# A change to a kernel

A Trainium2 kernel in raw Bass. Each change is traced through the code before it is run; then its result is given, and at the end why.

## The inputs

From the reference program:

~~~python
D_MODEL = 2048
BATCH = 1
SEQ = 512
DEPTH = 1
CHUNK = 64
D_MIX = D_MODEL
ATTN_WIDTH = D_MIX // 2
SSD_WIDTH = D_MIX - ATTN_WIDTH
ATTN_HEAD_DIM = 128
ATTN_Q_HEADS = ATTN_WIDTH // ATTN_HEAD_DIM
ATTN_KV_HEADS = 2
ROPE_THETA = 500000.0
ROPE_PARTIAL_DIV = 4
IDX_HEADS = 16
IDX_HEAD_DIM = 64
IDX_TOPK_MAX = 256
Q_BLOCK = 128
SSD_HEAD_DIM = 64
SSD_HEADS = SSD_WIDTH // SSD_HEAD_DIM
SSD_GROUPS = 4
SSD_HEADS_PER_GROUP = SSD_HEADS // SSD_GROUPS
SSD_STATE = 128
SSD_CONV = 4
SSD_CHUNK = CHUNK
SSD_XBC_WIDTH = SSD_WIDTH + 2 * SSD_GROUPS * SSD_STATE
DEEPNORM_ALPHA = (2.0 * DEPTH) ** 0.25
DEEPNORM_BETA = (8.0 * DEPTH) ** -0.25
LN_EPS = 1e-5
RMS_EPS = 1e-5
IN_WIDTHS = (
    ATTN_Q_HEADS * ATTN_HEAD_DIM,
    ATTN_KV_HEADS * ATTN_HEAD_DIM,
    ATTN_KV_HEADS * ATTN_HEAD_DIM,
    ATTN_WIDTH,
    IDX_HEADS * IDX_HEAD_DIM,
    IDX_HEAD_DIM,
    IDX_HEADS,
    SSD_WIDTH,
    SSD_XBC_WIDTH,
    SSD_HEADS,
)
IN_TOTAL = sum(IN_WIDTHS)
VALUE_COL = 2
def setup_inputs(seed=0):
    out = dict(first_inputs(seed))
    for name, value in second_inputs(seed + 1).items():
        if name != "x":
            out[name + "_2"] = value
    return out
def setup_inputs(seed=0):
    import zlib
    import numpy as np
    out = dict(_drawn_inputs(seed))
    spreads = {}
    factors = {'conv_b': 7.585,
     'ln_b': 3.834,
     'norm1_g_2': 5.291,
     'gm_norm_g_2': 8.0,
     'gm_bs_2': 4.269,
     'q_norm_g_2': 8.0,
     'k_norm_g_2': 8.0,
     'out_norm_g_2': 6.091,
     'norm2_g_2': 4.954,
     'b_group_2': 8.0,
     'b_route_2': 8.0}
    for name, (base, spread) in spreads.items():
        noise = np.random.default_rng([zlib.crc32(name.encode()), seed]).standard_normal(out[name].shape)
        drawn = base * np.exp(spread * noise) if base else spread * noise
        out[name] = __import__('jax').numpy.asarray(drawn.astype(out[name].dtype))
    for name, factor in factors.items():
        out[name] = (out[name] * factor).astype(out[name].dtype)
    return out
~~~

## The kernel

This version passes the check below. Parts that the changes do not touch are left out, as marked.

~~~python
import concourse.bass as bass
from concourse import mybir
from contextlib import ExitStack
import numpy as np
F32 = mybir.dt.float32
I32 = mybir.dt.int32
ALU = mybir.AluOpType
ACT = mybir.ActivationFunctionType
AX = mybir.AxisListType
P = 128
S = 512
D = 2048
TT = S // P
KD = D // P
# ... lines 15 to 30 left out
C_Q, C_K, C_ZA, C_QI, C_KI, C_Z, C_XBC, C_DT = 0, 1024, 1536, 2560, 3584, 3664, 4688, 6736
# ... lines 32 to 87 left out
def program(nc, a, out):
    ctx = ExitStack()
    with ctx:
# ... lines 91 to 97 left out
        RX = sb("RX", [P, 8192])
        RH = sb("RH", [P, 8192])
        RM = sb("RM", [P, 8192])
        RW = sb("RW", [P, 8192])
        RA = sb("RA", [P, 10240])
# ... lines 103 to 107 left out
        X = RX[:, :].rearrange("p (k t) -> p k t", k=KD)
        H = RH[:, :].rearrange("p (t d) -> p t d", t=TT)
        Hx = RH[:, :].rearrange("p (t k q) -> p t k q", t=TT, k=KD)
        M = RM[:, :].rearrange("p (k t) -> p k t", k=KD)
        W = RW[:, :].rearrange("p (s k n) -> p s k n", s=4, k=8)
        macc = RG[:, 0:2048]
        macc_halves = macc.rearrange("p (h c) -> p h c", h=2)
        mring = RG[:, 2048:6144].rearrange("p (s n) -> p s n", s=2)
        xs = RH[:, 0:4096].rearrange("p (t e) -> p t e", t=TT)
        bfm = RH[:, 4096:6144].rearrange("p (g t) -> p g t", g=SG)
        cfm = RH[:, 6144:8192].rearrange("p (g t) -> p g t", g=SG)
        btm = RA[:, 0:2048].rearrange("p (t e) -> p t e", t=TT)
        SL = RA[:, 2048:4096].rearrange("p (s t) -> p s t", s=4)
        CV = RA[:, 4096:5120].rearrange("p (s t) -> p s t", s=2)
        RAWS = [RA[:, b:b + 2048].rearrange("p (s t) -> p s t", s=4) for b in (5120, 7168)]
        sums_x = [RM[:, 2048 * n:2048 * n + 2048].rearrange("p (k t) -> p k t", k=8) for n in range(4)]
# ... lines 124 to 129 stand in the diff
        Hst = RA[:, 6144:7168]
        Dm = RA[:, 7168:8192].rearrange("p (s r l) -> p s r l", s=2, r=SR)
        Mt = [RA[:, b:b + 512].rearrange("p (r l) -> p r l", r=SR) for b in (8192, 8704, 9344)]
        sqj = RA[:, 7680:7936]
        Zk = RM[:, 4096:8192].rearrange("p (k t e) -> p t k e", k=8, t=TT)
        qT = RH[:, 0:4096].rearrange("p (h t) -> p h t", h=QH)
        qiT = RH[:, 4096:8192].rearrange("p (h t) -> p h t", h=QH)
        kT = RA[:, 0:1024].rearrange("p (h t) -> p h t", h=KVH)
        kiT = sb("kiT", [P, S])[:, :]
        V = RA[:, 1536:2560].rearrange("p (t e) -> p t e", t=TT)
        BIAS = [RA[:, 3072:3200], RA[:, 3200:3456], RA[:, 9216:9600], RA[:, 2560:3072]]
        R = [RA[:, b:b + 512] for b in (3584, 4096, 7680, 8192)]
        Pb = [RA[:, b:b + 1024].rearrange("p (h n) -> p h n", h=2) for b in (4608, 5632)]
# ... lines 143 to 154 left out
        T2 = RA[:, 4096:6144].rearrange("p (t e) -> p t e", t=TT)
        V2 = RA[:, 6144:8192].rearrange("p (t e) -> p t e", t=TT)
        SQ = RA[:, 8192:10240].rearrange("p (t e) -> p t e", t=TT)
        qT2 = RM[:, 0:2048].rearrange("p (h t) -> p h t", h=4)
        kT2 = RM[:, 2048:4096].rearrange("p (h t) -> p h t", h=4)
        Y = RM[:, 4096:8192].rearrange("p (t e) -> p t e", t=TT)
        yT = RM[:, 0:4096].rearrange("p (k t) -> p k t", k=8)
# ... lines 162 to 170 left out
        homes = [RX[:, 0:4096], RX[:, 4096:8192], RG[:, 0:4096], RW[:, 0:4096], RW[:, 4096:8192], RM[:, 0:4096], RM[:, 4096:8192], RH[:, 0:4096], RH[:, 4096:8192]]
# ... lines 172 to 186 left out
        XP = RM[:, 4096:8192].rearrange("p (k t) -> p k t", k=8)
        XS = [RA[:, b:b + 1024].rearrange("p (j t) -> p j t", j=8) for b in (6144, 8704)]
        XNs = [RA[:, 0:2048], RA[:, 4096:6144], RM[:, 4096:6144], RM[:, 6144:8192]]
# ... lines 190 to 286 left out
        slot_w_d = nc.dram_tensor("slot_w_d", (P, NOVER + 2), F32, kind="Internal").ap()
        w_in, w_out, w_in2, w_out2 = a["w_in"][0], a["w_out"][0], a["w_in_2"][0], a["w_out_2"][0]
        chunks = [("xbc", w_in, C_XBC + 512 * i, 512, 16, False) for i in range(4)]
        chunks += [("small", w_in, None, 96, 16, True)]
        chunks += [("z", w_in, C_Z + 512 * i, 512, 16, True) for i in range(2)]
        chunks += [("qi", w_in, C_QI + 512 * i, 512, 16, True) for i in range(2)]
        chunks += [("q", w_in, C_Q + 512 * i, 512, 16, True) for i in range(2)]
        chunks += [("kv", w_in, C_K, 512, 16, True)]
        chunks += [("za", w_in, C_ZA + 512 * i, 512, 16, False) for i in range(2)]
        chunks += [("out", w_out, 512 * i, 512, 16, True) for i in range(4)]
        chunks += [(k, w_in2, c, 512, 16, True) for k, c in (("q2", 1024), ("k2", 1536), ("v2", 2048), ("va", 512), ("ua", 0))]
        chunks += [("out2", w_out2, 512 * i, 512, 8, True) for i in range(4)]
        first = {}
# ... lines 300 to 306 stand in the diff
            return [(h, n) for h in range(kk // 8) for n in range(1 if kind == "small" else 2)]
        def releases(c):
            return [(1, 1), (0, 1), (0, 0), (1, 0)] if c in FAST else quarters(c)
        def loading(c, slots):
            order = quarters(c)
            if c in FAST or len(order) == len({h for h, _ in order}):
                return order
            return [(h, n if slots[2 * h] < slots[2 * h + 1] else 1 - n) for h, n in order]
        loads, load_of, release_of = [], {}, {}
        landed = [0, 0, 0, 0]
        slots_in_turn = [0, 1, 2, 3]
        for c, ch in enumerate(chunks):
            for q in loading(c, slots_in_turn[len(loads):len(loads) + len(quarters(c))]):
                s = slots_in_turn[len(loads)]
                landed[s] += 32 if ch[0] in ("small", "out2") else 16
                load_of[c, q] = (s, landed[s])
                loads.append((c, q))
            for q in releases(c):
                release_of[c, q] = len(slots_in_turn) - 3
                slots_in_turn.append(load_of[c, q][0])
        last_release = [max(release_of[x] for x in loads if load_of[x][0] == s) for s in range(4)]
# ... lines 328 to 334 stand in the diff
            at = 8 * (1 - h) if c in FAST_OUT else 8 * h
            return act[:, at:at + 8, 256 * tokens:256 * tokens + 256]
        def z_part(c, tokens, columns):
            at = 4 * (c - Z_AT) + 2 * columns
            return Zk[:, 2 * tokens:2 * tokens + 2, at:at + 2, :]
        def both_quarters(c, h, k):
            lo, hi = load_of[c, (h, 0)][0], load_of[c, (h, 1)][0]
            return W[:, lo:hi + 1:hi - lo, k, :]
        def quarter(c, q):
            return W[:, load_of[c, q][0], :, :]
        use, times = {}, [0] * 8
        def plan(key, b):
            use[key] = (b, times[b])
            times[b] += 1
        aux = [0]
        def plan_aux(key):
            plan(key, 4 + aux[0] % 4)
            aux[0] += 1
        def posts(c):
            kind = chunks[c][0]
            i = c - first[kind]
            if kind == "xbc":
                return [("T", c, j) for j in range(4)] if i < 3 else []
            if kind in ("q", "qi", "q2", "k2"):
                return [("T", c, j) for j in range(4)]
            return []
        MODS_IN_TURNS = {8: 1, 10: 1, 12: 2, 14: 1}
# ... lines 362 to 373 stand in the diff
            return Z_AT + t // KD, t % KD
        CUM_AT, ROWS_AT, KI_AT = at_step(3), at_step(5), at_step(6)
        FRONT_AT = {at_step(SSD_FIRST + 2 * i): i for i in range(16)}
        BACK_AT = {at_step(SSD_FIRST + 2 + 2 * i): i for i in range(16)}
        GATED_AT = (first["qi"] + 1, 1)
        STAGES = [list(range(0, 18)), list(range(18, 27))]
        IX_AT = first["q"]
# ... lines 381 to 387 stand in the diff
        HALVES = [(g, i, hh) for g in range(KVH) for i in range(TT) for hh in range(2)]
        LOGITS_AT, TURN_AT, PV_AT = {}, {}, {}
        t = 4
        for u, (g, i, hh) in enumerate(HALVES):
            LOGITS_AT[t] = u
            for f in range(i // 2 + 1):
                TURN_AT[t + 2 + f] = (u, f)
            PV_AT[t + 3 + i // 2] = u
            t += 1 + i // 2
        KV_AT = att_step(3)
        SB_AT = first["va"]
        SCORES_AT, LOGA_AT, SUMS_AT, HEAD_AT, SPATIAL_AT = {1: 0, 7: 1, 13: 2, 19: 3}, {5: 0, 11: 1, 17: 2, 24: 3}, {7: 0, 13: 1, 19: 2, 26: 3}, {11: 0, 18: 1, 23: 2, 30: 3}, 31
        GATED2_AT = (first["out2"], 3)
        FOLD_AT = (first["out2"] + 1, 6)
        TURN_ROWS_AT = {(first["out2"] + 2, 2 + n): (2 * n, 2 * n + 1) for n in range(4)}
        LAST2 = first["out2"] + 3
        WS_TURN_AT = 9
        CHOOSE_AT = [(IX_AT + 1, kt) for kt in (3, 4, 7, 8, 9, 10, 11)] + [(IX_AT + 2, kt) for kt in (1, 2, 3, 7, 8, 9, 10, 11, 13)]
        for kt in range(KD):
            plan_aux(("xT", kt))
        plan_aux("pack")
        def plan_inside(c):
            for kt in range(KD):
                if (c, kt) in MODSUM_AT:
                    plan_aux(("mod", MODSUM_AT[c, kt]))
# ... lines 413 to 415 left out
                if (c, kt) in POST_AT:
                    for k in posts(POST_AT[c, kt]):
# ... lines 418 to 425 left out
                if (c, kt) == KI_AT:
                    plan_aux(("T", first["small"], 0))
# ... lines 428 to 438 left out
                if (c, kt) == KV_AT:
                    for j in range(KVH):
                        plan_aux(("T", first["kv"], j))
# ... lines 442 to 469 left out
        for n, stage in enumerate(STAGES):
            for c in stage:
                for x in range(TT):
                    if (c, x) in MODSUM_TILE:
                        plan_aux(("mod", MODSUM_TILE[c, x]))
                if c in FAST:
                    for name, _, _, b in SEVEN:
                        plan(("P", c, name), (b + 2 * (FAST.index(c) % 2)) % 4)
# ... lines 478 to 483 left out
                if c > stage[0] and c != IX_AT and c - 1 not in POST_AT.values():
# ... lines 485 to 488 left out
            if n == 0:
                for tt in range(TT):
                    for q in range(4):
                        plan_aux(("hT", tt, q))
            if n == 1:
                plan("LT", 7)
                for tt in range(TT):
                    for q in range(2):
                        plan(("hS", tt, q), 4 + (2 * tt + q) % 3)
                for x in range(2):
                    plan(("LTT", x), 4 + x)
                plan("rank", 6)
                plan("slots0", 5)
                plan("slots", 6)
# ... lines 503 to 510 stand in the diff
        def filled(eng, key):
            b, n = use[key]
            eng.wait_ge(bank_full[b], n + 1)
            return ps[b]
        def freed(key):
            b, n = use[key]
            return bank_free[b], n + 1
        small_landed = sem("small_landed")
        x_landed = sem("x_landed")
        slot_free = sem("slot_free")
        w_landed = [sem(f"w_landed{i}") for i in range(4)]
        mod_landed = [sem("mod_landed0"), sem("mod_landed1")]
        mod_used = sem("mod_used")
# ... lines 524 to 526 left out
        LAST_OUT, FIRST_IN = first["out"] + 3, first["q2"]
# ... lines 528 to 548 left out
        def _(sp):
# ... lines 550 to 586 left out
            for c, q in loads:
                kind, w, col, width, kk, _ = chunks[c]
# ... lines 589 to 599 left out
                elif kind == "out2":
# ... lines 601 to 607 left out
                if (c, q) == (first["out2"] + 1, (0, 1)):
                    filled(sp, ("P", first["ua"], 3))
                    for m in range(0, 4):
                        expert_piece(m)
                if (c, q) == (first["out2"] + 2, (0, 1)):
# ... lines 613 to 672 left out
        def _(pool):
# ... lines 674 to 712 left out
            def gather(w, index):
                pool.indirect_dma_start(out=xg[w], out_offset=None, in_=xn2_rows, in_offset=bass.IndirectOffsetOnAxis(ap=index, axis=0),
                                        bounds_check=2 * S - 1, oob_is_err=False).then_inc(sem(f"xg_landed{w}"), 16)
            def scatter(w, index):
                pool.indirect_dma_start(out=out_rows, out_offset=bass.IndirectOffsetOnAxis(ap=index, axis=0), in_=yb[w], in_offset=None,
# ... lines 718 to 757 left out
        def _(pe):
# ... lines 759 to 791 left out
            def logits(u):
                g, i, hh = HALVES[u]
                nk = (i + 1) * P
                if u == 0:
                    for j in range(KVH):
                        pe.wait_ge(*freed(("T", first["kv"], j)))
# ... lines 798 to 816 left out
            def scores(h):
                if h == 0:
                    for jj in range(4):
                        pe.wait_ge(*freed(("T", first["q2"], jj)))
                        pe.wait_ge(*freed(("T", first["k2"], jj)))
# ... lines 822 to 837 left out
            def values(h):
                pe.wait_ge(sem("a_ready"), h + 1)
                bk = claim(("O", h))
                for i in range(TT):
                    for j in range(i + 1):
                        ins = nc.tensor.matmul(bk[:, i * P:(i + 1) * P], tri(ATall, j)[:, (i - j) * P:(i - j + 1) * P], V2[:, j, h * P:(h + 1) * P],
# ... lines 844 to 852 left out
            def beside(c, kt):
# ... lines 854 to 880 left out
                if (c, kt) in MODSUM_AT:
                    mod_sum(MODSUM_AT[c, kt])
                if (c, kt) == TURN_QI_AT:
                    post(IX_AT - 1)
                if (c, kt) in POST_AT:
                    post(POST_AT[c, kt])
# ... lines 887 to 893 left out
                if (c, kt) == KI_AT:
                    pe.wait_ge(sem("ki_ready"), 1)
                    transposes(("T", first["small"], 0), [TK[:, tt, :] for tt in range(TT)])
# ... lines 897 to 904 left out
                if (c, kt) == KV_AT:
                    pe.wait_ge(sem("rope_ready"), first["kv"] - first["qi"] + 1)
                    for j in range(KVH):
                        transposes(("T", first["kv"], j), [T[:, tt, j * P:(j + 1) * P] for tt in range(TT)])
# ... lines 909 to 915 left out
            def project(c):
                kind, w, col, width, kk, token_major = chunks[c]
                act = {"out": M, "out2": yT}.get(kind, X)
                banks = []
                for kt in range(kk):
# ... lines 921 to 924 left out
                    if c == first["out2"]:
# ... lines 926 to 931 left out
                    for j in range(4):
# ... lines 933 to 940 left out
                        elif token_major:
# ... lines 942 to 956 left out
            def project_first():
                banks = [claim(("P", 0, j)) for j in range(4)]
                for q in quarters(0):
# ... lines 960 to 962 left out
                    for k in range(8):
# ... lines 964 to 966 left out
                        for j in (2 * n, 2 * n + 1):
                            ins = nc.tensor.matmul(banks[j][:, :], quarter(0, q)[:, k, (j % 2) * P:(j % 2 + 1) * P], X[:, kt, :], start=kt == 0, stop=kt == KD - 1)
# ... lines 969 to 979 left out
            def project_seven(c):
                token_major = chunks[c][5]
                kt = 0
                for n, (name, factor, q, _) in enumerate(SEVEN):
# ... lines 984 to 987 left out
                        pe.wait_ge(sem("left_sums"), left_sums(c, factor))
                    if name in ("M1", "M2", "M3"):
                        s, count = load_of[c, q]
                        pe.wait_ge(w_landed[s], count)
                    elif name in ("M5", "M6", "M7"):
                        pe.wait_ge(sem("right_sums"), 3 * FAST.index(c) + ("M5", "M6", "M7").index(name) + 1)
                    for k in range(8):
                        for j in range(2):
                            part, tile = slice(256 * j, 256 * j + 256), slice(j * P, j * P + P)
                            x, y = (a[:, k, tile], b[:, k, :]) if token_major else (b[:, k, tile], a[:, k, :])
                            ins = nc.tensor.matmul(bk[:, part], x, y, start=name not in ("M2", "M3") and k + j == 0, stop=k == 7, skip_group_check=True)
                            if k + j == 0 and name in ("M6", "M7", "M4"):
                                ins.then_inc(slot_free, 1)
                            if k == 7 and j == 1:
                                full(ins, ("P", c, name))
                                if name == "M4":
# ... lines 1004 to 1008 left out
            def project_tiles(c, between):
                act = {"out": M, "out2": yT}.get(chunks[c][0], X)
                kk = chunks[c][4]
                for j in range(4):
                    bk = claim(("P", c, j))
                    if c == FIRST_IN:
                        for q in range(4):
                            pe.wait_ge(*freed(("hT", j, q)))
# ... lines 1017 to 1032 left out
                    if (c, j) in MODSUM_TILE:
                        mod_sum(MODSUM_TILE[c, j])
# ... lines 1035 to 1066 left out
            def turn_hidden(tt):
                pe.wait_ge(sem("xn_tile"), tt + 1)
                for q in range(4):
                    transposes(("hT", tt, q), [XRx[tt][:, 4 * q + k, :] for k in range(4)])
# ... lines 1071 to 1077 left out
            def post(c):
                kind = chunks[c][0]
                i = c - first[kind]
                for key in posts(c):
# ... lines 1082 to 1086 left out
                    elif kind in ("q2", "k2"):
                        pe.wait_ge(sem("norm_ready"), 2 if kind == "k2" else 1)
                        transposes(key, [T2[:, tt, j * P:(j + 1) * P] for tt in range(TT)])
                    else:
                        pe.wait_ge(sem("rope_ready"), c - first["qi"] + 1)
# ... lines 1092 to 1106 left out
            def stage(n):
                for c in STAGES[n]:
                    if c == LAST_OUT:
                        project_tiles(c, {2: (0,), 3: (1, 2)})
                    elif c == LAST2:
                        project_tiles(c, {})
                    elif c == FIRST_IN:
                        project_tiles(c, {0: (3,)})
                    elif c in FAST:
                        project_seven(c)
                    elif c == 0:
# ... lines 1118 to 1125 left out
                    if c > STAGES[n][0] and c != IX_AT and c - 1 not in POST_AT.values():
# ... lines 1127 to 1149 left out
            nc.tensor.matmul(bk[:, 0:P], C["before"], EM.rearrange("p t e -> p (t e)"), start=True, stop=False, skip_group_check=True)
# ... lines 1151 to 1240 left out
        def _(act):
            st = Steps(act, sem("act_done"))
            def fn(dst, src, func, s=None, v=None, **kw):
                st.do(nc.scalar.activation(dst, src, func, **kw), s, v)
# ... lines 1245 to 1247 left out
            for kt in range(1, KD, 2):
                bk = filled(act, ("xT", kt))
                fn(X[:, kt, :], bk[:, :], ACT.Copy, *freed(("xT", kt)))
# ... lines 1251 to 1255 left out
            def take_product(c, name, dst, func, done=None):
                key = ("P", c, name)
                src = pair(filled(act, key))
                if chunks[c][0] == "z":
                    src = src.rearrange("p t (k e) -> p t k e", k=2)
                fn(dst, src, func, *freed(key))
                if done is not None:
                    act.wait_ge(*freed(key))
                    act.sem_inc(done, 1)
            def copy_product(c, name, dst):
                take_product(c, name, dst, ACT.Copy)
            def raw(c, tokens, columns):
                return RAWS[c % 2][:, 2 * columns:2 * columns + 2, 256 * tokens:256 * tokens + 256]
            def take_post(c):
                kind = chunks[c][0]
                i = c - first[kind]
                for key in posts(c):
                    j = key[2]
                    bk = filled(act, key)
                    if kind == "xbc":
                        src = bk[:, :].rearrange("p (t e) -> p t e", t=TT)
                        dst = xs[:, :, (4 * i + j) * P:(4 * i + j + 1) * P] if i < 2 else btm[:, :, j * P:(j + 1) * P]
                        fn(dst, src, ACT.Copy, *freed(key))
                    elif kind == "q":
                        fn(qT[:, 4 * i + j, :], bk[:, :], ACT.Copy, *freed(key))
                    elif kind == "qi":
                        fn(qiT[:, 4 * i + j, :], bk[:, :], ACT.Copy, *freed(key))
                    elif kind == "q2":
                        fn(qT2[:, j, :], bk[:, :], ACT.Copy, *freed(key), scale=pack[:, 102:103])
                    elif kind == "k2":
                        fn(kT2[:, j, :], bk[:, :], ACT.Copy, *freed(key), scale=pack[:, 97:98])
            def work(c):
                kind = chunks[c][0]
                i = c - first[kind]
                for j in range(4):
                    key = ("P", c, j)
                    if kind == "xbc":
# ... lines 1293 to 1297 left out
                        if c + 1 in FAST and j == 1:
                            copy_product(c + 1, "M1", raw(c + 1, 0, 1))
                        if c + 1 in FAST and j == 3:
                            copy_product(c + 1, "M5", raw(c + 1, 1, 1))
                    elif kind == "z":
                        for name, tokens, columns in (("M3", 0, 1), ("M4", 1, 0), ("M4", 1, 1))[0:3 if j == 0 else 0]:
                            act.wait_ge(*freed(("P", c, name)))
                            z = z_part(c, tokens, columns)
                            fn(z, z, ACT.Silu, sem("z_ready"))
                    elif kind == "small":
                        fn(SM[:, j, :], filled(act, key)[:, 0:96], ACT.Copy, *freed(key))
                    elif kind == "za":
                        if i:
                            act.wait_ge(sem("attended"), j + 1)
                        fn(ZA[j], filled(act, key)[:, :], ACT.Silu, *freed(key))
# ... lines 1313 to 1330 stand in the diff
                if kind in ("q2", "k2"):
                    act.wait_ge(sem("mean_ready"), ("q2", "k2").index(kind) + 1)
                    fn(rs[:, 0:16], rs[:, 0:16], ACT.Sqrt, sem("root_ready"))
            def square_part(i, j):
                act.wait_ge(sem("part_ready"), 4 * i + j + 1)
                fn(junk, H[:, j, i * 512:(i + 1) * 512], ACT.Square, accum_out=ss[:, 4 * j + i:4 * j + i + 1])
                st.settle()
                act.sem_inc(sem("part_squared"), 1)
            def take_rows(tt):
                key = ("hS", tt, 0)
                bk = filled(act, key)
                if tt >= 2:
                    act.wait_ge(sem("rows_routed"), tt - 1)
                fn(XS[tt % 2][:, 0:4, :], bk[:, :].rearrange("p (j t) -> p j t", j=4), ACT.Copy, *freed(key))
# ... lines 1345 to 1349 left out
            def scale_row(tt):
# ... lines 1351 to 1353 left out
                fn(XNs[tt], H[:, tt, :], ACT.Copy, scale=rs[:, 16 + tt:17 + tt])
                st.settle()
                store_row(tt)
            def last_rows():
# ... lines 1358 to 1372 left out
                fn(LTs[0:36, :], filled(act, "LT")[0:36, :], ACT.Copy, sem("logits_taken"))
                act.wait_ge(sem("row_scaled"), 1)
                store_row(3)
                for u in range(2):
                    fn(xg[u], C["ones"][:, 0:1].to_broadcast([P, 1024]), ACT.Copy, sem("xg_zero"), scale=0.0)
                for tt in range(TT):
                    act.dma_start(out[0, tt * P:(tt + 1) * P, :], H[:, tt, :]).then_inc(sem("out_stored"), 16)
            def index_relu(part):
                for m in part:
                    hd, i = IX[m]
                    bk = filled(act, ("IX", i, hd))
                    if m >= len(R):
                        act.wait_ge(sem("relu_used"), m - len(R) + 1)
                    nk = (i + 1) * P
                    fn(R[m % len(R)][:, 0:nk], bk[:, 0:nk], ACT.Relu, *freed(("IX", i, hd)))
            def early_products(c, kt):
                kind = chunks[c][0]
                if kind == "z":
                    d12, d22 = z_part(c, 0, 1), z_part(c, 1, 1)
                elif kind == "kv":
# ... lines 1393 to 1410 stand in the diff
                    if kind == "kv":
                        take_product(c, "M2", T[:, 0:2, 0:256], ACT.Copy)
                    else:
                        take_product(c, "M2", T[:, 0:2, 0:256], ACT.Copy)
                    act.wait_ge(*freed(("P", c, "M2")))
                    act.sem_inc(sem("copied"), 1)
            def decays(i):
                act.wait_ge(sem("clamped"), i + 1)
                if i >= 2:
                    act.wait_ge(sem("decay_ready"), i - 1)
                fn(Dm[:, i % 2], Mt[i % 3], ACT.Exp, sem("diff_exp"))
            def load_steps(i):
                if i >= 3:
# ... lines 1424 to 1437 left out
            def ssd_rows():
                fn(packrow[0:64, :], filled(act, "rows")[0:64, 0:P], ACT.Copy, *freed("rows"), scale=-1.0)
                act.wait_ge(*freed("rows"))
                act.dma_start(rows_d, packrow[0:64, :]).then_inc(sem("act_stored"), 16)
                key = ("T", first["small"], 0)
                fn(kiT, filled(act, key)[:, :], ACT.Copy, *freed(key))
# ... lines 1444 to 1451 left out
            def take_gated():
                for ct in range(8):
                    fn(M[:, 8 + ct, :], filled(act, ("ZT", ct))[:, :], ACT.Copy, *freed(("ZT", ct)), scale=pack[:, 80 + ct:81 + ct])
            def take_keys():
                for j in range(KVH):
                    key = ("T", first["kv"], j)
                    fn(kT[:, j, :], filled(act, key)[:, :], ACT.Copy, *freed(key))
            def take_probs(u, f):
# ... lines 1460 to 1465 left out
                fn(PT[u % 2][:, 2 * f:2 * f + n, :], bk[:, 0:256 * n].rearrange("p (k n) -> p k n", k=n), ACT.Copy, *freed(key))
# ... lines 1467 to 1496 left out
            def take_head(h):
                key = ("yT", h)
                ct = (h + 4) % 8
                fn(yT[:, h, :], filled(act, key)[:, :], ACT.Copy, *freed(key), scale=pack[:, 88 + ct:89 + ct])
# ... lines 1501 to 1514 left out
            def stage(n):
                for c in STAGES[n]:
# ... lines 1517 to 1546 left out
                    if chunks[c][0] == "xbc" and c in FAST:
                        copy_product(c, "M2", raw(c, 0, 0))
                    elif chunks[c][0] == "xbc":
                        for j in range(4):
                            key = ("P", c, j)
                            fn(RAWS[c % 2][:, j, :], filled(act, key)[:, :], ACT.Copy, *freed(key))
                    if c > STAGES[n][0] and chunks[c][0] != "xbc" and c != IX_AT and c - 1 not in POST_AT.values():
                        take_post(c - 1)
                    for kt in range(KD):
                        t = KD * (c - ZA_AT) + kt
                        if c in FAST and c >= Z_AT:
# ... lines 1558 to 1567 left out
                        if (c, kt) == (Z_AT + 2, 11):
# ... lines 1569 to 1571 left out
                        if (c, kt) in POST_AT:
                            take_post(POST_AT[c, kt])
# ... lines 1574 to 1589 left out
                    if chunks[c][0] == "small":
# ... lines 1591 to 1605 left out
            def square_row(tt):
                if tt == 3:
                    for q in range(4):
                        filled(act, ("hT", 0, q))
                act.wait_ge(sem("h_rows"), tt + 1)
                fn(XR[tt], H[:, tt, :], ACT.Square, sem("squares_done"), accum_out=ss[:, tt:tt + 1])
            def normal_row(tt):
# ... lines 1613 to 1615 left out
                fn(XR[tt], H[:, tt, :], ACT.Copy, sem("xn_tile"), scale=ss[:, 8 + tt:9 + tt])
            def take_hidden(tt):
                for q in (2, 3):
                    key = ("hT", tt, q)
                    bk = filled(act, key)
                    for k in range(4):
                        kt = 4 * q + k
                        fn(X[:, kt, tt * P:(tt + 1) * P], bk[:, k * P:(k + 1) * P], ACT.Identity, *(freed(key) if k == 3 else (None, None)),
# ... lines 1624 to 1640 left out
            def copy_gu(u):
                nc.scalar.activation(GUs[u], ps[2][:, 0:256], ACT.Copy).then_inc(sem("gu_copied"), 1)
# ... lines 1643 to 1667 left out
        def _(dve):
            v = nc.vector
            st = Steps(dve, sem("dve_done"))
# ... lines 1671 to 1698 left out
            def mod_take(vec):
                key = ("mod", vec)
                bk = filled(dve, key)
                if vec in (3, 4):
# ... lines 1703 to 1707 left out
                    st.do(v.tensor_reduce(MV[:, vec, :].rearrange("p (h j) -> p h j", h=2), modm.rearrange("p h b j -> p h j b"), AX.X, ALU.add))
                else:
# ... lines 1710 to 1712 left out
                    st.do(v.tensor_reduce(MV[:, vec, :], modm.rearrange("p b k -> p k b"), AX.X, ALU.add))
# ... lines 1714 to 1733 left out
            def index_sums(part):
                for m in part:
# ... lines 1736 to 1744 left out
                    else:
                        dve.wait_ge(sem("relu_used"), IX.index((hd - 1, i)) + 1)
# ... lines 1747 to 1785 left out
            def take_hidden(tt):
                for q in (0, 1):
                    key = ("hT", tt, q)
                    bk = filled(dve, key)
                    for k in range(4):
                        kt = 4 * q + k
                        ts(X[:, kt, tt * P:(tt + 1) * P], bk[:, k * P:(k + 1) * P], G1[:, kt:kt + 1], MV[:, 0, kt:kt + 1], ALU.mult, ALU.add,
# ... lines 1793 to 1797 left out
            def sum_left(c):
                A = {x: left(c, x) for x in ("A11", "A12", "A21", "A22", "S1", "S2", "S3", "S4")}
                tt_(A["S1"], A["A21"], A["A22"], ALU.add, sem("left_sums"))
                dve.wait_ge(*st.last)
                tt_(A["S2"], A["S1"], A["A11"], ALU.subtract, sem("left_sums"))
                dve.wait_ge(*st.last)
                sum_left_rest(c)
# ... lines 1805 to 1812 left out
            def other_sums(c):
# ... lines 1814 to 1816 left out
                dve.wait_ge(sem("right_sums"), 3 * FAST.index(c) + 1)
                b11, b12, b21, b22 = (quarter(c, q) for q in ((0, 0), (0, 1), (1, 0), (1, 1)))
                tt_(b12, b22, b12, ALU.subtract, sem("right_sums"))
                dve.wait_ge(sem("right_sums"), 3 * FAST.index(c) + 2)
                tt_(b11, b12, b11, ALU.subtract)
                filled(dve, ("P", c, "M2"))
                tt_(b21, b21, b12, ALU.subtract)
                st.settle()
                dve.sem_inc(sem("right_sums"), 1)
            def parts(c):
                kind = chunks[c][0]
                if kind == "xbc":
                    return [RAWS[c % 2][:, 2 * n:2 * n + 2, 256 * t:256 * t + 256] for t, n in ((0, 1), (1, 0), (1, 1))] * 2
                if kind == "z":
# ... lines 1831 to 1836 stand in the diff
                d12, d21, d22, r12, r21, r22 = parts(c)
                def ended(name):
                    bk = product(c, name)
                    return bk.rearrange("p t (k e) -> p t k e", k=2) if chunks[c][0] == "z" else bk
                if kt == 11:
                    dve.wait_ge(*freed(("P", c, "M1")))
# ... lines 1843 to 1849 stand in the diff
                        filled(dve, ("Y", 15))
                    tt_(d21, d12, ended("M7"), ALU.add, *freed(("P", c, "M7")))
                    tt_(r12, d12, ended("M3"), ALU.add, *freed(("P", c, "M3")))
                    dve.wait_ge(*freed(("P", c, "M7")))
                    dve.wait_ge(*freed(("P", c, "M5")))
                    tt_(r22, d22, d21, ALU.add)
                if kt == KD:
                    tt_(r21, d21, ended("M4"), ALU.add, *freed(("P", c, "M4")))
            def combine_out(c, kt):
                i = c - first["out"]
                def h(tokens, columns):
                    at = 512 * i + 256 * columns
                    return H[:, 2 * tokens:2 * tokens + 2, at:at + 256]
                d12, d22, d21 = out_parts
                if kt == 8:
                    stt(h(0, 0), h(0, 0), ALPHA, product(c, "M2"), ALU.mult, ALU.add, *freed(("P", c, "M2")))
                if kt == 11:
                    dve.wait_ge(*freed(("P", c, "M1")))
                    tt_(d12, d12, product(c, "M6"), ALU.add, *freed(("P", c, "M6")))
                    dve.wait_ge(*freed(("P", c, "M6")))
                    stt(h(0, 1), h(0, 1), ALPHA, d12, ALU.mult, ALU.add)
                if kt == 13:
                    tt_(d21, d12, product(c, "M7"), ALU.add, *freed(("P", c, "M7")))
                    st.settle()
                    tt_(h(0, 1), h(0, 1), product(c, "M3"), ALU.add, *freed(("P", c, "M3")))
                    dve.wait_ge(*freed(("P", c, "M7")))
                    dve.wait_ge(*freed(("P", c, "M5")))
                    tt_(d22, d22, d21, ALU.add)
                    stt(h(1, 0), h(1, 0), ALPHA, d21, ALU.mult, ALU.add)
                    st.settle()
                    stt(h(1, 1), h(1, 1), ALPHA, d22, ALU.mult, ALU.add)
                if kt == KD:
                    st.settle()
                    tt_(h(1, 0), h(1, 0), product(c, "M4"), ALU.add, *freed(("P", c, "M4")))
                    for name in ("M2", "M3", "M4"):
# ... lines 1885 to 1910 left out
            for kt in range(0, KD, 2):
                st.do(v.tensor_copy(X[:, kt, :], filled(dve, ("xT", kt))[:, :]), *freed(("xT", kt)))
# ... lines 1913 to 1918 left out
            sum_left(1)
# ... lines 1920 to 1945 left out
            def work(c):
                kind = chunks[c][0]
                i = c - first[kind]
                if kind == "xbc":
                    for j in range(4):
                        if c in FAST:
                            for name in ("M2", "M3", "M4"):
# ... lines 1953 to 1967 left out
                elif kind == "small":
# ... lines 1969 to 1976 left out
                elif kind in ("q", "kv", "qi"):
                    dve.wait_ge(sem("copied"), c - first["qi"] + 2)
                    dve.wait_ge(*freed(("P", c, "M3")))
                    dve.wait_ge(*freed(("P", c, "M4")))
# ... lines 1981 to 1983 left out
                    elif kind == "kv":
# ... lines 1985 to 1988 left out
                elif kind == "out":
# ... lines 1990 to 1997 left out
                elif kind in ("q2", "k2"):
                    n = ("q2", "k2").index(kind)
                    dve.wait_ge(sem("copied"), 7 + n)
                    sq = SQ[:, :, :].rearrange("p t (h d) -> p (t h) d", d=P)
                    st.do(v.tensor_reduce(ss[:, 0:16], sq, AX.X, ALU.add))
# ... lines 2003 to 2005 left out
                    x = T2[:, :, :].rearrange("p t (h d) -> p (t h) d", d=P)
                    tt_(x, x, per(rs[:, 0:16], [P, 16, P]), ALU.mult, sem("norm_ready"))
                elif kind == "out2":
# ... lines 2009 to 2017 left out
            def add_part(c, tt):
                key = ("P", c, tt)
                cols = slice((c - first["out2"]) * 512, (c - first["out2"] + 1) * 512)
# ... lines 2021 to 2025 left out
            def fold_router():
# ... lines 2027 to 2030 left out
                st.do(v.tensor_reduce(wsh, WRsh.rearrange("p k e -> p e k"), AX.X, ALU.add), sem("shift_folded"))
# ... lines 2032 to 2039 left out
            def mean_row2(tt):
                dve.wait_ge(sem("part_squared"), 13 + tt)
                st.do(v.tensor_reduce(ss[:, 16 + tt:17 + tt], ss[:, 4 * tt:4 * tt + 4], AX.X, ALU.add))
# ... lines 2043 to 2134 left out
            def take(u):
# ... lines 2136 to 2139 left out
                st.do(v.tensor_copy(M[:, h0:h0 + 2, i * P:(i + 1) * P], bk[:, 0:256].rearrange("p (r q) -> p r q", r=2)), *freed(key))
            def gate_heads(g):
                st.settle()
                for j in range(4):
                    dve.wait_ge(*freed(("P", ZA_AT + g, j)))
                    tt_(M[:, 4 * g + j, :], M[:, 4 * g + j, :], ZA[j], ALU.mult, sem("attended"))
# ... lines 2146 to 2176 left out
            def take_values(h):
# ... lines 2178 to 2184 left out
                st.do(v.tensor_reduce(ss[:, 16 + 4 * h:20 + 4 * h], hsq, AX.X, ALU.add))
# ... lines 2186 to 2191 left out
            def va_mean():
# ... lines 2193 to 2195 left out
                st.do(v.tensor_reduce(ss[:, 0:16], SQ[:, :, :].rearrange("p t (h d) -> p (t h) d", d=P), AX.X, ALU.add))
# ... lines 2197 to 2204 left out
            def gate_spatial():
# ... lines 2206 to 2218 left out
                st.do(v.tensor_reduce(ss[:, 0:16], SQ[:, :, :].rearrange("p t (h d) -> p (t h) d", d=P), AX.X, ALU.add))
# ... lines 2220 to 2227 left out
            def stage(n):
                for c in STAGES[n]:
# ... lines 2230 to 2249 left out
                        scale_head(2)
                        take_values(3)
                        scale_head(3)
                        gate_spatial()
                        continue
                    if c == Z_AT:
                        take_sums()
                        dve.wait_ge(sem("cum_exp"), 1)
                    if c > STAGES[n][0] and c - 1 in LATE_WORK:
                        work(c - 1)
                    if c == first["small"]:
                        sum_left_rest(Z_AT)
                    if c == first["out"]:
# ... lines 2263 to 2268 stand in the diff
                    for kt in range(KD):
                        if c in FAST and kt == 5:
                            other_sums(c)
                        if c in FAST and kt in (8, 11, 13):
                            (combine_out if c in FAST_OUT else combine)(c, kt)
                        if (c, kt) in MODSUM_AT:
                            mod_take(MODSUM_AT[c, kt])
                        if 0 <= c - ZA_AT < 2:
                            attend(KD * (c - ZA_AT) + kt)
                        if (c, kt) in FRONT_AT:
                            i = FRONT_AT[c, kt]
                            if i == 0:
                                clamp(0)
# ... lines 2282 to 2286 left out
                        if (c, kt) == (Z_AT + 2, 9):
# ... lines 2288 to 2290 left out
                        if (c, kt) in CHOOSE_AT:
                            choose(CHOOSE_AT.index((c, kt)))
                        mod_steps(MODS_AT.get((c, kt), 0))
                    if c == ZA_AT + 1:
                        gate_heads(1)
                    if c and c + 1 in FAST:
                        first_sum(c + 1)
                    if c in FAST:
                        (combine_out if c in FAST_OUT else combine)(c, KD)
# ... lines 2300 to 2303 left out
                    elif c == LAST2:
                        last_rows(c)
                    elif chunks[c][0] == "xbc":
                        work(c)
                    elif c not in LATE_WORK and c not in FAST_OUT:
# ... lines 2309 to 2322 left out
            st.do(v.tensor_reduce(gm1[:, :], gl, AX.X, ALU.max))
# ... lines 2324 to 2326 left out
            def first_of(onehot, scratch_max, width):
# ... lines 2328 to 2331 left out
                st.do(v.tensor_reduce(scratch_max, onehot, AX.X, ALU.max))
# ... lines 2333 to 2337 left out
            st.do(v.tensor_reduce(pg[:, :], r4[:, :, :], AX.X, ALU.add))
# ... lines 2339 to 2343 left out
            st.do(v.tensor_reduce(el[:, :, :], el3[:, :, :, :].rearrange("p t g j -> p t j g"), AX.X, ALU.add))
            st.settle()
            st.do(v.tensor_reduce(e1v[:, :], el[:, :, :], AX.X, ALU.max))
# ... lines 2347 to 2351 left out
            st.do(v.tensor_reduce(e2v[:, :], el[:, :, :], AX.X, ALU.max))
# ... lines 2353 to 2369 left out
            st.do(v.tensor_reduce(rank_[:, :].rearrange("p (k t) -> p k t", k=2), prod, AX.X, ALU.add))
# ... lines 2371 to 2377 left out
            st.do(v.tensor_reduce(nbk[:, :], cnt, AX.X, ALU.add))
# ... lines 2379 to 2394 left out
            st.do(v.tensor_reduce(full64[:, :], passed, AX.X, ALU.add))
# ... lines 2396 to 2426 left out
            st.do(v.tensor_reduce(dot, dots, AX.X, ALU.add))
# ... lines 2428 to 2477 left out
            st.do(v.tensor_reduce(permf, perm_of, AX.X, ALU.add))
# ... lines 2479 to 2482 left out
            def overflow():
                tt_(over_of, bend[0:1, :].unsqueeze(1).to_broadcast([1, NOVER, NE]), per(C["block_no"][0:1, 0:NOVER], [1, NOVER, NE]), ALU.is_le)
                st.settle()
                st.do(v.tensor_reduce(blke[:, :], over_of, AX.X, ALU.add))
# ... lines 2487 to 2549 left out
~~~

## The check

Each version is built for the chip and then run in the instruction-level simulator with its race detector on. The run must end, and the outputs must be finite and agree with the reference within bounds. A version can fail by a data race, a semaphore race, a deadlock, NaN or inf, wrong values, a read of memory that it has not written, or a refusal by the build. The simulator fills memory that was never written with NaN and refuses most reads of bytes that still belong to an earlier tile.

## Change 1, to the kernel above

~~~diff
--- before.py
+++ after.py
@@ -124,6 +124,8 @@
         sums_late = sums_x[0:2] + [RG[:, b:b + 2048].rearrange("p (k t) -> p k t", k=8) for b in (2048, 4096)]
         T_PARTS = {first: [RA[:, b:b + 512].rearrange("p (t e) -> p t e", t=2) for b in (1024, second)] for first, second in ((0, 4096), (1, 9600))}
         sums_out = [RX[:, 2048 * n:2048 * n + 2048].rearrange("p (k t) -> p k t", k=8) for n in range(4)]
+        sums_in = [RM[:, b:b + 2048].rearrange("p (k t) -> p k t", k=8) for b in (4096, 6144)] + [RA[:, b:b + 2048].rearrange("p (k t) -> p k t", k=8) for b in (0, 2048)]
+        key_parts = [RA[:, 6144 + 512 * n:6656 + 512 * n].rearrange("p (t e) -> p t e", t=2) for n in range(3)]
         out_parts = [RA[:, 4096 + 512 * n:4608 + 512 * n].rearrange("p (t e) -> p t e", t=2) for n in range(3)]
         xdt = RA[:, 2048:4096].rearrange("p (s e) -> p s e", s=2)
         xdd = RA[:, 4096:6144].rearrange("p (s e) -> p s e", s=2)
@@ -300,7 +302,8 @@
         for n, ch in enumerate(chunks):
             first.setdefault(ch[0], n)
         FAST_X, FAST_OUT = [1, 2, 3] + list(range(first["z"], first["za"])), [first["out"] + 1, first["out"] + 2]
-        FAST = FAST_X + FAST_OUT
+        FAST_IN = [first["k2"], first["v2"]]
+        FAST = FAST_X + FAST_OUT + FAST_IN
         Z_AT = first["z"]
         def quarters(c):
             kind, kk = chunks[c][0], chunks[c][4]
@@ -328,7 +331,7 @@
         SEVEN = (("M1", "A11", (0, 0), 0), ("M5", "S1", (0, 1), 1), ("M2", "A12", (1, 0), 0), ("M3", "S4", (1, 1), 1),
                  ("M6", "S2", (0, 1), 2), ("M7", "S3", (0, 0), 3), ("M4", "A22", (1, 0), 0))
         def left(c, name):
-            act, sums = (M, sums_out) if c in FAST_OUT else (X, sums_late if c >= Z_AT else sums_x)
+            act, sums = (M, sums_out) if c in FAST_OUT else (X, sums_in if c in FAST_IN else sums_late if c >= Z_AT else sums_x)
             if name[0] == "S":
                 return sums[int(name[1]) - 1]
             tokens, h = int(name[1]) - 1, int(name[2]) - 1
@@ -362,12 +365,13 @@
         MODS_AFTER_SUMS, MODS_AFTER_FIRST = 3, 4
         MODS_AT = {(c, kt): 1 for c, steps in ((1, (7, 8, 9, 10, 12)), (2, (7, 8, 9, 10, 12)), (3, (7, 8, 9, 10, 12, 13)),
                                                (12, (0, 2, 4, 6, 8, 10, 12, 14, 15)), (13, (0, 2, 4, 6, 8, 10, 11, 12, 13, 14)),
-                                               (14, (6, 8, 9, 10, 11, 12, 13)), (15, (7, 8, 9, 10, 12)), (16, (7, 8, 9, 10, 12)))
+                                               (14, (6, 8, 9, 10, 11, 12, 13, 14)), (15, (7, 8, 9, 10, 12)), (16, (7, 8, 9, 10, 11, 12)),
+                                               (19, (1, 2, 3, 4, 7, 8, 9, 10, 12, 13)), (20, (1, 2, 3, 4, 7, 8, 9, 10, 12, 13)))
                    for kt in steps}
-        MODS_AT.update({(18, 15): 7, (19, 5): 3, (19, 7): 3, (19, 9): 3, (19, 13): 3, (20, 15): 13})
+        MODS_AT.update({(18, 15): 10})
         MODS_BEFORE_Z = sum(MODS_IN_TURNS.values()) + MODS_AFTER_SUMS + MODS_AFTER_FIRST + sum(n for (c, _), n in MODS_AT.items() if c < Z_AT)
-        MODSUM_AT = {(1, 11): 0, (12, 8): 1, (14, 8): 2, (19, 11): 4}
-        MODSUM_TILE = {(18, 1): 3}
+        MODSUM_AT = {(1, 11): 0, (12, 8): 1, (14, 8): 2, (16, 11): 3, (19, 6): 4}
+        MODSUM_TILE = {}
         MODSUM = {20: 5}
         SSD_FIRST = 8
         def at_step(t):
@@ -381,7 +385,7 @@
         IX = [(hd + u, i) for hd in range(0, IH, 2) for i in range(1, TT) for u in range(2)]
         TURN_QI_AT = (IX_AT, 4)
         INDEX_AT = {(IX_AT + (6 + n) // KD, (6 + n) % KD): range(4 * n, 4 * n + 4) for n in range(len(IX) // 4)}
-        POST_AT = {(c + 1, 8 if c in FAST else 12): c for c in (first["qi"], first["q"], first["q"] + 1, first["q2"], first["k2"])}
+        POST_AT = {(c + 1, 8 if c + 1 in FAST else 12): c for c in (first["qi"], first["q"], first["q"] + 1, first["q2"], first["k2"])}
         ZA_AT = first["za"]
         def att_step(t):
             return ZA_AT + t // KD, t % KD
@@ -503,8 +507,8 @@
         LEFT_ORDER = ("S1", "S2", "S4", "S3")
         LATE_WORK = [c for c in FAST if chunks[c][0] in ("qi", "q", "kv")]
         def left_sums(c, name):
-            if c in FAST_OUT:
-                return 7 + LEFT_ORDER.index(name)
+            if c in FAST_OUT or c in FAST_IN:
+                return (7 if c in FAST_OUT else 11) + LEFT_ORDER.index(name)
             return {"S4": 5, "S3": 6}[name] if c >= Z_AT and name in ("S3", "S4") else LEFT_ORDER.index(name) + 1
         bank_full = [sem(f"bank_full{i}") for i in range(8)]
         bank_free = [sem(f"bank_free{i}") for i in range(8)]
@@ -1313,18 +1317,17 @@
                     elif kind in ("va", "ua"):
                         fn((VA if kind == "va" else UA)[:, j, :], filled(act, key)[:, :], ACT.Gelu, *freed(key))
                     elif kind in ("q2", "k2"):
-                        fn(T2[:, j, :], filled(act, key)[:, :], ACT.Copy, *freed(key))
+                        if c not in FAST:
+                            fn(T2[:, j, :], filled(act, key)[:, :], ACT.Copy, *freed(key))
                         if j == 3:
                             for tt in range(TT):
-                                act.wait_ge(*freed(("P", c, tt)))
+                                act.wait_ge(*freed(("P", c, ("M2", "M3", "M4", "M4")[tt] if c in FAST else tt)))
                                 fn(SQ[:, tt, :], T2[:, tt, :], ACT.Square)
                     elif kind == "out2":
                         if i == 2 and j == 0:
                             for k in range(1, 8, 2):
                                 fn(XP[:, k, :], filled(act, ("hR", k))[:, :], ACT.Copy, *freed(("hR", k)))
                         square_part(i, j)
-                    elif kind == "v2":
-                        fn(V2[:, j, :], filled(act, key)[:, :], ACT.Copy, *freed(key))
                 if kind in ("small", "va", "q2", "k2", "ua"):
                     st.settle()
                     act.sem_inc(sem("copied"), 1)
@@ -1393,18 +1396,26 @@
                     d12, d22 = V[:, 0:2, :], V[:, 2:4, :]
                 elif kind == "out":
                     d12, d22 = out_parts[0:2]
+                elif kind == "k2":
+                    d12, d22 = key_parts[0:2]
+                elif kind == "v2":
+                    d12, d22 = V2[:, 0:2, 256:512], V2[:, 2:4, 256:512]
                 else:
                     d12, d22 = T_PARTS[c >= IX_AT]
                 if kt == 2:
                     if kind == "out" and FAST_OUT.index(c):
                         act.wait_ge(*freed(("P", c - 1, "M4")))
-                    if c - 1 in FAST and kind in ("qi", "q") and chunks[c - 1][0] in ("qi", "q"):
+                    if kind == "k2":
+                        act.wait_ge(*freed(("hT", 3, 0)))
+                    if kind == "v2" or c - 1 in FAST and kind in ("qi", "q") and chunks[c - 1][0] in ("qi", "q"):
                         act.wait_ge(*freed(("P", c - 1, "M4")))
                     take_product(c, "M1", d12, ACT.Copy)
                 if kt == 4:
                     take_product(c, "M5", d22, ACT.Copy)
                 if kt == 10 and kind == "z":
                     take_product(c, "M2", z_part(c, 0, 0), ACT.Silu, sem("z_ready"))
+                elif kt == 10 and kind in ("k2", "v2"):
+                    take_product(c, "M2", (T2 if kind == "k2" else V2)[:, 0:2, 0:256], ACT.Copy)
                 elif kt == 10 and kind != "out":
                     if c == Z_AT + 2:
                         filled(act, ("Y", 15))
@@ -1831,6 +1842,11 @@
                     return [z_part(c, *x) for x in ((0, 1), (1, 0), (1, 1))] * 2
                 if kind == "kv":
                     return [V[:, 0:2, :], T[:, 2:4, 0:256], V[:, 2:4, :]] * 2
+                if kind == "v2":
+                    return [V2[:, 2 * t:2 * t + 2, 256 * n:256 * n + 256] for t, n in ((0, 1), (1, 0), (1, 1))] * 2
+                if kind == "k2":
+                    d12, d22, d21 = key_parts
+                    return [d12, d21, d22] + [T2[:, 2 * t:2 * t + 2, 256 * n:256 * n + 256] for t, n in ((0, 1), (1, 0), (1, 1))]
                 d12, d22 = T_PARTS[c >= IX_AT]
                 return [d12, T[:, 2:4, 0:256], d22, T[:, 0:2, 256:512], T[:, 2:4, 0:256], T[:, 2:4, 256:512]]
             def combine(c, kt):
@@ -1843,7 +1859,7 @@
                     tt_(d12, d12, ended("M6"), ALU.add, *freed(("P", c, "M6")))
                 if kt == 13:
                     dve.wait_ge(*freed(("P", c, "M6")))
-                    if chunks[c][0] in ("qi", "q", "kv"):
+                    if chunks[c][0] in ("qi", "q", "kv", "k2"):
                         for k in posts(c - 1):
                             dve.wait_ge(*freed(k))
                     if c == Z_AT + 2:
@@ -2263,6 +2279,10 @@
                         filled(dve, ("P", c - 1, 3))
                         dve.wait_ge(sem("attended"), 8)
                         sum_left(c + 1)
+                    if c == FIRST_IN:
+                        for q in (2, 3):
+                            dve.wait_ge(*freed(("hT", 3, q)))
+                        sum_left(c + 1)
                     for x in range(TT):
                         if (c, x) in MODSUM_TILE:
                             mod_take(MODSUM_TILE[c, x])
~~~

### Trace

1. The diff in order.
 - Views: `sums_in` (RM 4096:8192, RA 0:4096) and `key_parts` (RA 6144:7680, three of 512).
 - `FAST_IN = [19, 20]`, so `FAST` has 12 entries.
 - `left` gets `sums_in` for chunks 19 and 20.
 - `MODS_AT`, `MODSUM_AT` and `MODSUM_TILE` are rescheduled; `POST_AT` tests `c + 1`.
 - `left_sums` gives 11 to 14 for chunks 19 and 20.
 - ACT `work`: k2 no longer copies banks, its squares wait on product keys, and the v2 copy is gone.
 - ACT `early_products`: destinations and waits for k2 and v2.
 - DVE `parts` and `combine`: k2 and v2 cases.
 - DVE `stage`: `sum_left(19)` at the start of chunk 18.

2. Chunk numbers: xbc 0-3, small 4, z 5-6, qi 7-8, q 9-10, kv 11, za 12-13, out 14-17, q2 18, k2 19, v2 20, va 21, ua 22, out2 23-26. `FAST` is 1,2,3,5..11,15,16,19,20. `FAST.index(19)` is 10 and `FAST.index(20)` is 11, so the `right_sums` targets are 31..33 and 34..36. They continue from 30 after chunk 16. `first_sum(c + 1)` runs at c = 18 and c = 19, once per new chunk.

3. Is the `left_sums` count right? `sum_left(1)` gives 1..4, `sum_left_rest(Z_AT)` 5..6, `sum_left(15)` 7..10 and the new `sum_left(19)` 11..14. `LEFT_ORDER` starts with S1, so M5 of chunk 19 waits for 11. That agrees, and chunk 20 reuses the same sums.

4. Modulation steps. Before Z: 5 + 3 + 4 + 5 + 5 + 6 = 28. Chunks 12 and 13 add 9 and 10, giving 47. Chunk 14 adds 8 (55), chunk 15 adds 5 (60), and chunk 16 has had kt 7,8,9,10 before kt 11, giving 64 at `(16, 11): 3`. That is 4 × 16. Chunk 16 ends at 66, chunk 18 at 76, and kt 1..4 of chunk 19 give 80 at `(19, 6): 4`. Chunk 20 ends at 96 for vector 5. The mod take comes before the step at the same kt, so each sum closes on exactly 16 steps. The GpSimd side of these loads is left out.

5. `POST_AT`: chunk 7 → (8, 8), 9 → (10, 8), 10 → (11, 8), all as before. Chunk 18 moves to (19, 8) and chunk 19 to (20, 8). The plan, PE and ACT all read the same table, so their bank counts stay paired.

6. Banks for chunk 19 with index 10 (even): M1 0, M5 1, M2 0, M3 1, M6 2, M7 3, M4 0. For chunk 20 the offset is 2: M1 2, M5 3, M2 2, M3 3, M6 0, M7 1, M4 2. Both `plan` and `use` come from `SEVEN`, so every claim has its own count. Each product is freed once: M1, M5 and M2 on ACT, M6, M7, M3 and M4 on DVE.

7. `copied` counts: small 1, the five chunks 7..11 take it to 6, q2 7, k2 8. The new branch `elif kt == 10 and kind in ("k2", "v2")` does not reach the `sem_inc` of `copied`. `work` increments it once for k2. DVE waits for `7 + n`, that is 7 and 8. This holds.

8. Who fills T2 for k2? T2 is `[P, 4, 512]`, so `T2[:, tt, :]` spans 512 columns.
 - Tokens 0:2, columns 0:256: ACT at kt 10 from M2, freeing M2.
 - Tokens 0:2, columns 256:512 (r12): DVE at kt 13, `tt_(r12, d12, ended("M3"), ALU.add, *freed(("P", c, "M3")))`.
 - Tokens 2:4, columns 256:512 (r22): DVE at kt 13, after the waits on freed M7 and M5.
 - Tokens 2:4, columns 0:256 (r21): DVE at kt KD, freeing M4.

9. Do the squares wait for all of that? The line is `act.wait_ge(*freed(("P", c, ("M2", "M3", "M4", "M4")[tt] ...)))` followed by `fn(SQ[:, tt, :], T2[:, tt, :], ACT.Square)`.
 - tt = 2 and 3 wait for M4. DVE issued r22 before r21 on its FIFO queue, so both column halves are covered.
 - tt = 1 waits for M3, the completion of r12. ACT's own M2 copy was awaited at tt = 0. Covered.
 - tt = 0 waits for M2 only: bank 0's count, which ACT raised itself at kt 10. It then reads `T2[:, 0, 0:512]`, of which columns 256:512 belong to r12.

10. Does anything earlier on ACT imply r12 is done? The printed ACT instructions of chunk 19 are M1 at kt 2, M5 at kt 4, the q2 posts at kt 8 and M2 at kt 10. None waits for M3's free. In `work`, k2 does nothing for j = 0..2, since `if c not in FAST` is false. The `mean_ready` wait comes after the squares. Some ACT stage lines around the kt loop are left out, but no printed line supplies the order.

11. The timing goes the wrong way too. PE order is M1, M5, M2, M3, M6, M7, M4. DVE at kt 13 first waits for M6 freed, then consumes M7, then writes r12. The tt = 0 square is eligible once M2 has been copied, about three products earlier. It would read the old q2 values in columns 256:512 of token tile 0 while DVE is still to write them. The engines run independently unless a semaphore joins them, as the Trainium skill's overview states. This is an unordered ACT read against a DVE write.

12. `key_parts` and V2 overlap in RA 6144:7680. Chunk 20's M1 copy waits for `freed(("P", c - 1, "M4"))`, which is the completion of r21, the last reader of d21. r22, the reader of d22, is earlier on DVE. The reuse is ordered.

13. v2 works in place: d12 = r12, d21 = r21, d22 = r22, as xbc does. M7 is awaited before r22 is formed, and M2 has its own quadrant. V2 is complete at M4. Its reader's waits are partly left out, and the removed ACT copy had raised bank frees that the seven products now raise.

14. `sum_left(19)` reads X[:, 0:8, 256:512], part of which DVE wrote in `take_hidden(3)`. The new waits name only q = 2 and 3, ACT's parts. Is DVE's own write awaited? The Trainium skill's VectorE page says the DRAIN does not make a same-engine read-after-write safe. The end of `take_hidden` and the lines between it and this point are left out, so this remains possible but not established.

15. Weighing. The sums, counts, banks and modulation schedule all agree. The fault resting on printed lines is the tt = 0 square of k2, which waits for M2 although half its columns come with M3. It stands on every schedule unless a left-out ACT line orders it. Stale finite q2 values would also spoil the norm, but the race detector should report the overlap first. The forecast is a data race between ACT's square and DVE's r12 on T2.

Verdict before the run: it fails with a data race (chance of passing: 5 in 100).

### Result

The version failed with a data race.

~~~text
RaceCondition: Single-core race (core 0)
READ(RX) without proper synchronization with prior op WRITE(RX) which is DVE instruction #924, but this READ is only synchronized with DVE instructions through #923.
Prior Instruction I-12308 : DVE TensorScalarPtr wait:S[bank_full6]>=69 out=[dt.float32@RX_set+384:[[8192, 128], [1, 128]]] in=[dt.float32@bank6_set:[[512, 128], [1, 128]], dt.float32@G1_set:[[16, 128], [1, 1]], dt.float32@MV_set:[[96, 128], [1, 1]]] op0=AluOpType.mult reverse0=False op1=AluOpType.add reverse1=False apply_transpose=False is_tensor_scalar_addr=False is_scalar_tensor_tensor=False is_tensor_tensor_scan=False negate_second_output=False  update:S[dve_done]++1
Current Instruction I-12319 : DVE TensorTensor wait:S[bank_free5]>=64 out=[dt.float32@RM_set+4096:[[8192, 128], [1, 2048]]] in=[dt.float32@RX_set+256:[[8192, 128], [512, 8], [1, 256]], dt.float32@RX_set+4352:[[8192, 128], [512, 8], [1, 256]]] op=AluOpType.add  update:S[left_sums]++1
~~~

## Trying a fix

Step 14's open question is this fault: #924, on `bank_full6`, writes RX+384 from `("hT", 3, 0)`; the S1 add reads RX+256 after only ACT's q 2 and 3 (`bank_free5` ≥ 64). Add DVE's q 0 and 1. Step 9's tt = 0 square needs M3 besides M2.

~~~diff
--- before.py
+++ after.py
@@ -1322,5 +1322,7 @@
                         if j == 3:
                             for tt in range(TT):
-                                act.wait_ge(*freed(("P", c, ("M2", "M3", "M4", "M4")[tt] if c in FAST else tt)))
+                                if c in FAST and tt == 0:
+                                    act.wait_ge(*freed(("P", c, "M2")))
+                                act.wait_ge(*freed(("P", c, ("M3", "M3", "M4", "M4")[tt] if c in FAST else tt)))
                                 fn(SQ[:, tt, :], T2[:, tt, :], ACT.Square)
                     elif kind == "out2":
@@ -2281,5 +2283,5 @@
                         sum_left(c + 1)
                     if c == FIRST_IN:
-                        for q in (2, 3):
+                        for q in range(4):
                             dve.wait_ge(*freed(("hT", 3, q)))
                         sum_left(c + 1)
~~~

Waits on all four frees of hidden tile 3 cover both engines' writes of X before the sums. Token tile 0's square now follows ACT's M2 copy and DVE's M3 sum. No count changes, and M4 was already awaited in the same loop, so no new cycle appears. The remaining risk is a fault hidden behind the first one, in left-out readers of V2 or users of RA 0:4096 and RM 4096:8192. Passing is somewhat more likely than not. Chance of passing: 66 in 100.

The patched version passed the check.

The pass confirms that the four waits end the reported race; the patched version was not run on a chip. The patch cures the fault: the frees of q 0 and 1 order DVE's own writes before the sums. The square hunk was not tested alone, so step 9's fault is not proven by a run. What it gives up is the tt = 0 square's overlap with DVE's M3 sum, which writes part of its input.

## Why change 1 failed

The Trainium skill's VectorE page decides it: queue order does not make a same-engine read after write safe. Before the change no printed DVE sum read these slices after `take_hidden(3)` wrote them (`sum_left(1)` reads the same bytes much earlier); the printed reader, PE, waits in `project_tiles` for all four q of a tile.

Harm on a chip is unclear: the page finds one intervening DVE op enough, and seven writes follow the named one, but kt 7's may directly precede S1.

The trace in hindsight. The outcome was right, but the deciding step 9 is not the reported cause. Step 14 asked about the real pair and left it "possible but not established", resting on left-out lines. The result settles that doubt.

Step 1 is false: "`FAST` has 12 entries"; it has 14 (3 + 7 + 2 + 2). Step 2 is false: "`FAST.index(19)` is 10 and `FAST.index(20)` is 11"; they are 12 and 13, with targets 37..39 and 40..42, continuing from 36. Step 6's "index 10 (even)" is 12, so its banks hold. Step 15's "should report the overlap first" is false: the S1 read was reported.

The square at tt = 0 stays a likely second fault: no run reported it, and the patched version, which waits for both M2 and M3, no longer has it.

To carry over. When a new read covers a buffer, list the writer of every slice and require a wait that covers the completion of each write, the reading engine's own writes included (for these an explicit drain serves too).
